# A change to a kernel

A Trainium2 kernel in Tile. Each change is traced through the code before it is run; then its result is given, and at the end why.

## The inputs

From the reference program:

~~~python
D_MODEL = 1024
BATCH = 1
SEQ = 1024
DEPTH = 1
PLE_DIM = 256
D_FF = 2816
SSM_GROUP_CH = 16
SSM_GROUPS = 32
D_SSM = SSM_GROUPS * SSM_GROUP_CH
SSM_STATE = 64
GMLP_HEADS = 8
GMLP_HEAD_DIM = 64
D_GMLP = GMLP_HEADS * GMLP_HEAD_DIM
CHUNK = 128
D_IN = D_SSM + 2 * D_GMLP + 2 * D_MODEL
LN_EPS = 1e-5
DEEPNORM_ALPHA = (2.0 * DEPTH) ** 0.25
DEEPNORM_BETA = (8.0 * DEPTH) ** -0.25
kernel_name = "hybrid_s5_gmlp_macaron_deepnorm"
_first_inputs = setup_inputs
_narrow_inputs = setup_inputs
~~~

The reference program's inputs, by name, type and shape:

~~~text
x: float32 [1, 1024, 1024]
p: float32 [1, 1, 1024, 256]
ffn1_w_in: float32 [1, 1024, 5632]
ffn1_w_out: float32 [1, 2816, 1024]
ln1_g: float32 [1, 1024]
ln1_b: float32 [1, 1024]
mix_w_in: float32 [1, 1024, 3584]
ssm_lambda_re: float32 [1, 32, 64]
ssm_lambda_im: float32 [1, 32, 64]
ssm_log_dt: float32 [1, 32]
ssm_b_re: float32 [1, 32, 64, 16]
ssm_b_im: float32 [1, 32, 64, 16]
ssm_c_re: float32 [1, 32, 16, 64]
ssm_c_im: float32 [1, 32, 16, 64]
ssm_d: float32 [1, 512]
ssm_glu_w: float32 [1, 512, 512]
ssm_glu_b: float32 [1, 512]
gmlp_ln_g: float32 [1, 512]
gmlp_ln_b: float32 [1, 512]
gmlp_w_s: float32 [1, 8, 128, 128]
gmlp_b_s: float32 [1, 8, 128]
up_a: float32 [1, 512, 1024]
up_b: float32 [1, 512, 1024]
mix_w_out: float32 [1, 1024, 1024]
ln2_g: float32 [1, 1024]
ln2_b: float32 [1, 1024]
ffn2_w_in: float32 [1, 1024, 5632]
ffn2_w_out: float32 [1, 2816, 1024]
ln3_g: float32 [1, 1024]
ln3_b: float32 [1, 1024]
ple_w_proj: float32 [1, 256, 1024]
ple_w_gate: float32 [1, 1024, 1024]
~~~

## The kernel

This version passes the check below. Parts that the changes do not touch are left out, as marked.

~~~python
import math
from contextlib import ExitStack
import concourse.bass as bass
import concourse.tile as tile
from concourse import mybir
from concourse.masks import make_identity
from concourse._compat import with_exitstack
F32 = mybir.dt.float32
F32R = mybir.dt.float32r
I32 = mybir.dt.int32
AF = mybir.ActivationFunctionType
ALU = mybir.AluOpType
PSUM = bass.MemoryType.PSUM
DRAM = bass.MemoryType.DRAM
P = 128
T = 1024
D = 1024
NT = T // P
KD = D // P
FF = 2816
NF = FF // P
HT = T // 2
# ... lines 23 to 34 left out
WBUFS = 5
RAWBUFS = 3
AHEAD = 3
XC = ("B11", "B21", "B22", "T1", "T2", "T3", "T4")
SWEEPS = ((0, 1, 2), (3, 4, 5), (6, 7))
PSWEEPS = ((0, 4, 1), (5, 2, 6), (3, 7))
LN_US = 13.0
MAGIC = 12582912.0
@with_exitstack
def hybrid_layer(ctx, tc, t, out):
    nc = tc.nc
    DVE, ACT, POOL, PE = nc.vector, nc.scalar, nc.gpsimd, nc.tensor
    def pool(name, bufs=1, side="left", **kw):
        return tc.tile_pool(name=name, bufs=bufs, side=side, **kw)
    const = ctx.enter_context(pool("const"))
    wraw_p = ctx.enter_context(pool("wraw", RAWBUFS))
    wsp_p = ctx.enter_context(pool("wsp", WBUFS))
    ps = ctx.enter_context(tc.tile_pool(name="ps", bufs=6, space=PSUM))
    pst = ctx.enter_context(tc.tile_pool(name="pst", bufs=2, space=PSUM))
    dram = ctx.enter_context(tc.tile_pool(name="dram", bufs=1, space=DRAM))
    def bank(name):
        return ps.tile([P, 512], F32, name=name, tag="mm")
    def tbank(name):
        return pst.tile([P, 512], F32, name=name, tag="tr")
    def split(hi, lo, src):
        ACT.copy(out=hi, in_=src)
        DVE.tensor_sub(out=lo, in0=src, in1=hi.bitcast(F32))
    pe_us = [0.0]
    put_off = []
    def defer(us, key, fn):
        put_off.append((pe_us[0] + us, key, fn))
# ... lines 66 to 77 left out
    def need(*keys):
        run_due(lambda e: e[1] in keys)
    jobs, job_at = [], {}
    made = {}
    def add_job(key, kind, raws):
        job_at[key] = len(jobs)
# ... lines 84 to 93 left out
    def ffn_jobs(nm, w_in, w_out, sweeps):
        for f in range(NF):
            add_job((nm, "h", f), "pair", [[(0, 1024, cols(w_in, f * P, P))], [(0, 1024, cols(w_in, FF + f * P, P))]])
        out_jobs(nm, w_out, NF, sweeps)
    def out_jobs(nm, w_out, n, sweeps):
        for si in range(len(sweeps)):
            for f in range(n):
                add_job((nm, "o", si, f), "out", [[(0, 1024, w_out[f * P:(f + 1) * P, :])]])
    ffn_jobs("f1", w1i, w1o, SWEEPS)
    for nm, c0 in (("zv", 2 * DS), ("za", 0), ("zu", DS)):
        for q in range(4):
            add_unit((nm, q), [(0, 1024, wm[q * 256:(q + 1) * 256, c0:c0 + 512].rearrange("(k p) c -> p k c", p=P))])
    for m in range(KD):
        for nm, c0 in (("ga", 3 * DS), ("gb", 3 * DS + D)):
# ... lines 108 to 113 left out
    ffn_jobs("f2", w2i, w2o, SWEEPS)
# ... lines 115 to 119 left out
    loads = [(ji, pieces) for ji, (_, _, raws) in enumerate(jobs) for pieces in raws]
    first_load = {}
    for li, (ji, _) in enumerate(loads):
        first_load.setdefault(ji, li)
    loaded, g_loaded = [], {}
    phase = {}
    def load_raws(upto):
        while len(loaded) <= min(upto, len(loads) - 1):
            i = len(loaded)
            ji, pieces = loads[i]
            raw = wraw_p.tile([P, 1024], F32, name=f"wr{i}", tag="raw")
            for o, n, src in pieces:
                dst = raw[:, o:o + n]
                if len(src.shape) == 3:
                    dst = dst.rearrange("p (k c) -> p k c", c=src.shape[2])
                nc.sync.dma_start(out=dst, in_=src)
            loaded.append(raw)
    def load_g(ji):
        key, kind, _ = jobs[ji]
        if kind == "out" and ji not in g_loaded and key[0] in phase:
            nm, _, si, f = key
            tts = phase[nm]["sweeps"][si]
            g = phase[nm]["graw"].tile([P, 3 * P], F32, name=f"gr_{nm}_{si}_{f}", tag="graw")
            i = 0
            while i < len(tts):
                n = 1
                while i + n < len(tts) and tts[i + n] == tts[i] + n:
                    n += 1
                nc.sync.dma_start(out=g[:, i * P:(i + n) * P], in_=phase[nm]["g_d"][f, :, tts[i] * P:(tts[i] + n) * P])
# ... lines 149 to 155 stand in the diff
            if kind == "pair" and "pair" not in phase or kind == "out" and key[0] not in phase:
                return
            li = first_load[i]
            load_raws(li + len(raws) - 1)
            if kind == "pair":
                made[key] = make_pair(i, loaded[li], loaded[li + 1])
            else:
                hi = wsp_p.tile([P, 1024], F32R, name=f"wh{i}", tag="hi")
                lo = wsp_p.tile([P, 1024], F32R, name=f"wl{i}", tag="lo")
                split(hi, lo, loaded[li])
                made[key] = (hi, lo)
                if kind == "out":
                    load_g(i)
                    g, ph = g_loaded.pop(i), phase[key[0]]
                    gh = ph["ghl"].tile([P, 3 * P], F32R, name=f"gh{i}", tag="gh")
                    gl = ph["ghl"].tile([P, 3 * P], F32R, name=f"gl{i}", tag="gl")
                    n = len(ph["sweeps"][key[2]]) * P
                    split(gh[:, :n], gl[:, :n], g[:, :n])
# ... lines 174 to 180 stand in the diff
        sp_, sm = phase["pair"]
        s12 = sp_.tile([P, 1024], F32, name=f"s12_{i}", tag="s")
        s34 = sp_.tile([P, 1024], F32, name=f"s34_{i}", tag="s")
        a11, a12, a21, a22 = rg[:, :512], rg[:, 512:], ru[:, :512], ru[:, 512:]
        s1, s2, s3, s4 = s12[:, :512], s12[:, 512:], s34[:, :512], s34[:, 512:]
        big = lambda nm: (wsp_p.tile([P, 1024], F32R, name=f"wh{nm}{i}", tag="hi"),
                          wsp_p.tile([P, 1024], F32R, name=f"wl{nm}{i}", tag="lo"))
        b1 = big("a")
        split(*b1, rg)
        DVE.tensor_tensor(out=s1, in0=a21, in1=a22, op=ALU.add)
        DVE.tensor_tensor(out=s2, in0=s1, in1=a11, op=ALU.subtract)
        b2 = big("s")
        split(*b2, s12)
        DVE.tensor_tensor(out=s3, in0=a11, in1=a21, op=ALU.subtract)
        DVE.tensor_tensor(out=s4, in0=a12, in1=s2, op=ALU.subtract)
        b3 = big("t")
        split(*b3, s34)
        b4 = (sm.tile([P, 512], F32R, name=f"wh4_{i}", tag="h4"), sm.tile([P, 512], F32R, name=f"wl4_{i}", tag="l4"))
        split(*b4, a22)
        v = lambda a, o: a[:, o:o + 512].rearrange("p (k c) -> p k c", c=P)
        two = lambda b, o: (v(b[0], o), v(b[1], o))
        return {"A11": two(b1, 0), "A12": two(b1, 512), "S1": two(b2, 0), "S2": two(b2, 512),
                "S3": two(b3, 0), "S4": two(b3, 512), "A22": two(b4, 0)}
    def take(key, ahead):
        make_jobs(job_at[key] + ahead)
        return made.pop(key)
    def unit(key, inner):
        hi, lo = take(key, AHEAD)
        v = lambda a: a.rearrange("p (k c) -> p k c", c=inner)
        return v(hi), v(lo)
    ident = const.tile([P, P], F32, name="ident")
    make_identity(nc, ident)
    def load_ln(p, g, b, n, nm):
# ... lines 214 to 216 left out
        for i, (w, v) in enumerate(((gt, g), (bt, b))):
            nc.gpsimd.dma_start(out=w, in_=v[0].partition_broadcast(P))
            if n == D:
# ... lines 220 to 222 left out
    small = ctx.enter_context(pool("small", 3))
    def normalize(y, n, nm):
        nst = n // 512
        st = small.tile([P, 2, 6], F32, name=f"st_{nm}", tag="st")
        for i in range(nst):
            DVE.bn_stats(out=st[:, i, :], in_=y[:, i * 512:(i + 1) * 512])
        mv = small.tile([P, 2], F32, name=f"mv_{nm}", tag="mv")
        DVE.bn_aggr(out=mv, in_=st[:, :nst, :].rearrange("p a b -> p (a b)"))
        r = small.tile([P, 4], F32, name=f"rs_{nm}", tag="rs")
        h, rv, w = r[:, 0:1], r[:, 1:2], r[:, 2:3]
        DVE.tensor_scalar(out=h, in0=mv[:, 1:2], scalar1=EPS, scalar2=0.5, op0=ALU.add, op1=ALU.mult)
        DVE.tensor_scalar(out=rv.bitcast(I32), in0=h.bitcast(I32), scalar1=-0.5,
                          scalar2=float(0x5F3759DF - (1 << 22) - (1 << 31)), op0=ALU.mult, op1=ALU.add)
        for _ in range(3):
            DVE.scalar_tensor_tensor(out=w, in0=rv, scalar=h, in1=rv, op0=ALU.mult, op1=ALU.mult)
            DVE.scalar_tensor_tensor(out=rv, in0=w, scalar=-1.5, in1=rv, op0=ALU.add, op1=ALU.mult)
        DVE.tensor_scalar(out=y, in0=y, scalar1=mv[:, 0:1], scalar2=rv, op0=ALU.subtract, op1=ALU.mult)
    def to_T(src, xh, xl, tt, nm, tmp=None, gbT=None, qs=(0, 1)):
        for q in qs:
            tb = tbank(f"xt_{nm}_{tt}_{q}")
            for i in range(4):
                k = 4 * q + i
                PE.transpose(tb[:, i * P:(i + 1) * P], src[:, k * P:(k + 1) * P], ident)
            if gbT is not None:
                xf = tmp.tile([P, 512], F32, name=f"xf_{nm}_{tt}_{q}", tag="sg")
                for i in range(4):
                    k = 4 * q + i
                    ACT.activation(out=xf[:, i * P:(i + 1) * P], in_=tb[:, i * P:(i + 1) * P], func=AF.Identity,
                                   scale=gbT[:, 0, k:k + 1], bias=gbT[:, 1, k:k + 1])
                tb = xf
            split(xh[:, 4 * q:4 * q + 4, tt * P:(tt + 1) * P], xl[:, 4 * q:4 * q + 4, tt * P:(tt + 1) * P],
                  tb.rearrange("p (k c) -> p k c", c=P))
    halves = {}
    def to_blocks(src, xc, tt, nm, tmp, gbT=None, qs=(0, 1)):
        j, h = tt % 4, tt // 4
        for q in qs:
            tb = tbank(f"xt_{nm}_{tt}_{q}")
            for i in range(4):
                k = 4 * q + i
                PE.transpose(tb[:, i * P:(i + 1) * P], src[:, k * P:(k + 1) * P], ident)
            if q == 0:
                halves[nm, tt] = tmp.tile([P, 1024], F32, name=f"xr_{nm}_{tt}", tag="s")
            xr = halves[nm, tt][:, q * 512:(q + 1) * 512]
            if gbT is None:
                ACT.copy(out=xr, in_=tb)
            else:
                for i in range(4):
                    k = 4 * q + i
                    ACT.activation(out=xr[:, i * P:(i + 1) * P], in_=tb[:, i * P:(i + 1) * P], func=AF.Identity,
                                   scale=gbT[:, 0, k:k + 1], bias=gbT[:, 1, k:k + 1])
            def put(name, x):
                cs = slice(j * P, (j + 1) * P)
                split(xc[name][0][:, :, cs], xc[name][1][:, :, cs], x.rearrange("p (k c) -> p k c", c=P))
            if (h, q) != (1, 0):
                put(("B11", "B21", None, "B22")[2 * h + q], xr)
        if 1 not in qs or h == 0:
            return
        x11, x12, x21, x22 = (halves[nm, j + 4 * h_][:, q_ * 512:(q_ + 1) * 512] for q_ in range(2) for h_ in range(2))
        sub = lambda o, a, b: DVE.tensor_tensor(out=o, in0=a, in1=b, op=ALU.subtract)
        sub(x11, x12, x11)
        put("T1", x11)
        sub(x12, x22, x12)
        sub(x22, x22, x11)
        put("T2", x22)
# ... lines 287 to 299 stand in the diff
            PE.matmul(idle[:, 0:P], lhsT=ident, rhs=ident, start=True, stop=True)
    def mm3(acc, a, b, start, stop):
        (ah, al), (bh, bl) = a, b
        PE.matmul(acc, lhsT=ah, rhs=bh, start=start, stop=False)
        PE.matmul(acc, lhsT=ah, rhs=bl, start=False, stop=False)
        PE.matmul(acc, lhsT=al, rhs=bh, start=False, stop=stop)
        pe_us[0] += 3 * 0.216 * bh.shape[-1] / 512
    def three(acc, terms):
        n = len(terms)
        for i, (a, b) in enumerate(terms):
# ... lines 310 to 313 left out
    def snake(accs, n, lhs, rhs, done):
# ... lines 315 to 318 left out
        for q in order:
            for i, acc in enumerate(accs):
# ... lines 321 to 326 left out
    def prod(acc, cs, a, b, start, stop):
        for k in range(HK):
            tick()
            (ah, al), (bh, bl) = (x[:, k, :] for x in a), (x[:, k, cs] for x in b)
            for i, (p, q) in enumerate(((ah, bh), (ah, bl), (al, bh))):
                PE.matmul(acc[:, cs], lhsT=p, rhs=q, start=start and k == 0 and i == 0, stop=stop and k == HK - 1 and i == 2,
                          skip_group_check=True)
            pe_us[0] += 3 * 0.233 * bh.shape[-1] / 512
# ... lines 335 to 347 stand in the diff
            p(b3, "S1", "T1", True, False)
            ACT.copy(out=s5, in_=b3[:, cs])
            p(b1, "S2", "T2", False, False)
            ACT.copy(out=s2, in_=b1[:, cs])
            p(b2, "A12", "B21", True, True)
            DVE.tensor_tensor(out=s1, in0=s1, in1=b2[:, cs], op=ALU.add)
            ACT.activation(out=s1, in_=s1, func=AF.Silu)
            p(b1, "S3", "T3", False, False)
            ACT.copy(out=s3, in_=b1[:, cs])
            p(b3, "S4", "B22", False, True)
            DVE.tensor_tensor(out=s2, in0=s2, in1=b3[:, cs], op=ALU.add)
            ACT.activation(out=s2, in_=s2, func=AF.Silu)
            DVE.tensor_tensor(out=s3, in0=s3, in1=s5, op=ALU.add)
            p(b1, "A22", "T4", False, True)
            DVE.scalar_tensor_tensor(out=s1, in0=s1, scalar=0.5, in1=b1[:, cs], op0=ALU.mult, op1=ALU.mult)
            DVE.scalar_tensor_tensor(out=s2, in0=s2, scalar=0.5, in1=s3, op0=ALU.mult, op1=ALU.mult)
# ... lines 364 to 374 stand in the diff
            tail = 2
            def products(f, i, tt):
                wh, wl, gh, gl = ops[f]
                c = slice(i * P, (i + 1) * P)
                for dh in range(2):
                    ds_ = slice(dh * 512, (dh + 1) * 512)
# ... lines 381 to 397 stand in the diff
                    products(f, i, tt)
                y = ys[tt]
                for dh in range(2):
                    ds_ = slice(dh * 512, (dh + 1) * 512)
# ... lines 402 to 411 stand in the diff
    x_v = t["x"][0].rearrange("(n p) d -> n p d", p=P)
    g1_d = dram.tile([NF, P, T], F32, name="g1_d")
    g2_d = dram.tile([NF, P, T], F32, name="g2_d")
    mix_d = dram.tile([KD, P, T], F32, name="mix_d")
    x1_d = dram.tile([NT, P, D], F32, name="x1_d")
# ... lines 417 to 444 stand in the diff
    xt_p = xt_stack.enter_context(pool("xt1", side="right"))
    xh = xt_p.tile([P, KD, T], F32R, name="xh")
    xl = xt_p.tile([P, KD, T], F32R, name="xl")
    def store(x_d):
        return lambda tt: lambda y: nc.gpsimd.dma_start(out=x_d[tt], in_=y)
# ... lines 450 to 456 stand in the diff
    prm = ssm_params(nc, par_p, pool, t, ident, tbank, par, lambda: tc.manual_schedule(engines={POOL.engine}))
    def after1(tt, y):
        def keep():
# ... lines 460 to 466 stand in the diff
            nc.gpsimd.dma_start(out=y, in_=src(tt))
# ... lines 468 to 474 stand in the diff
    z1 = slots_stack.enter_context(pool("z1"))
    def z_block(nm, lhs, evac):
        us = [unit((nm, q), 512) for q in range(4)]
        for half in range(2):
            need(*[("x", 4 * half + i) for i in range(4)])
            accs = [bank(f"p{nm}_{4 * half + i}") for i in range(4)]
            snake(accs, KD, lambda i, k: (lhs(xh, k, 4 * half + i), lhs(xl, k, 4 * half + i)),
                  lambda k: at(us[k // 2], slice(None), k % 2), lambda i, acc: evac(4 * half + i, acc))
    with ExitStack() as mx:
# ... lines 484 to 486 left out
        last = {}
        def ev_v(tt, pz):
            ACT.activation(out=v[:, tt, :], in_=pz, func=AF.Gelu_apprx_tanh)
            normalize(v[:, tt, :], 512, f"v_{tt}")
            last["v"] = DVE.tensor_tensor(out=v[:, tt, :], in0=v[:, tt, :], in1=gbv[0], op=ALU.mult)
            last["p"] = POOL.tensor_tensor(out=v[:, tt, :], in0=v[:, tt, :], in1=gbv[1], op=ALU.add)
# ... lines 493 to 496 left out
        z2 = slots_stack.enter_context(pool("z2"))
        mp = mx.enter_context(pool("mp"))
        sigp = mx.enter_context(pool("sigp", 2))
# ... lines 500 to 504 left out
        POOL.affine_select(out=wsn, in_=wsn, pattern=[[0, HEADS], [-1, CHUNK]], compare_op=ALU.is_ge, fill=0.0,
                           base=0, channel_multiplier=1)
        def ws_T(q):
            tb = tbank(f"ws_{q}")
            for i in range(4):
                PE.transpose(tb[:, i * P:(i + 1) * P], wsn[:, 4 * q + i, :], ident)
            ACT.copy(out=wst[:, 4 * q:4 * q + 4, :], in_=tb.rearrange("p (h s) -> p h s", s=CHUNK))
        for q in range(2):
            defer(50.0, ("ws", q), lambda q=q: ws_T(q))
        za = z2.tile([P, NG, QS, CH], F32, name="za", tag="za")
        def ev_a(s, pz):
            last["a"] = ACT.copy(out=za[:, :, QS - 1 - s, :], in_=pz.rearrange("p (g i) -> p g i", i=CH))
        z_block("za", strided, ev_a)
        xg = z2.tile([P, NG, NCK], F32, name="xg", tag="zb")
        def xg_T(q):
            tb = tbank(f"xg_{q}")
            for i in range(4):
                PE.transpose(tb[:, i * P:(i + 1) * P], za[:, 4 * q + i, :, :].rearrange("p s i -> p (s i)"), ident)
            (ACT.copy if q % 2 else DVE.tensor_copy)(out=xg[:, 4 * q:4 * q + 4, :], in_=tb.rearrange("p (g c) -> p g c", c=NCK))
        for q in range(NG // 4):
            defer(3.0 + 1.3 * q, ("xg", q), lambda q=q: xg_T(q))
        u = z2.tile([P, NT, 512], F32, name="u", tag="za")
        z_block("zu", nat, lambda tt, pz: ACT.activation(out=u[:, tt, :], in_=pz, func=AF.Gelu_apprx_tanh))
        need(("ws", 0), ("ws", 1))
# ... lines 529 to 535 left out
        def gate(m, gi, h):
# ... lines 537 to 540 left out
            hs = slice(h * 512, (h + 1) * 512)
# ... lines 542 to 552 left out
        def y_T(j, q):
            tb = tbank(f"yt_{j}_{q}")
            for i in range(4):
                PE.transpose(tb[:, i * P:(i + 1) * P], y[:, 4 * q + i, j * P:(j + 1) * P], ident)
            v_ = lambda a: a[:, j, :].rearrange("p (c s) -> p s c", s=QS)[:, 4 * q:4 * q + 4, :]
            split(v_(yg["h"]), v_(yg["l"]), tb.rearrange("p (s c) -> p s c", c=NCK))
        for i in range(4 * KD):
            if i % 3 == 0 and i // 3 <= n_slices:
                with ExitStack() as st:
                    for ins in last.values() if i == 0 else ():
                        st.enter_context(tc.issue_after(ins.ins))
                    more = next(slices, None) is not None
                if not more:
                    ssm_stack.close()
                    glp = mx.enter_context(pool("glp"))
# ... lines 568 to 571 left out
                    for j in range(8):
                        defer(9.0 + 1.6 * j, ("y", j), lambda j=j: y_T(j // 2, j % 2))
            gate(i // 4, (i // 2) % 2, i % 2)
        need(*[("y", j) for j in range(8)])
        xt_stack.close()
        ab_stack = ExitStack()
        yb_p = ab_stack.enter_context(pool("yb", side="right"))
        ybh = yb_p.tile([P, 4, T], F32R, name="ybh")
        ybl = yb_p.tile([P, 4, T], F32R, name="ybl")
        def yb_T(h, j):
            tb = tbank(f"yb_{h}_{j}")
            for i in range(4):
                PE.transpose(tb[:, i * P:(i + 1) * P], u[:, 4 * h + i, j * P:(j + 1) * P], ident)
            hs = slice(h * 512, (h + 1) * 512)
            split(ybh[:, j, hs], ybl[:, j, hs], tb)
        wgl = [unit(("gl", q), DS) for q in range(2)]
        for j in range(8):
            defer(1.0 + 2.4 * j, ("yb", j), lambda j=j: yb_T(j // 4, j % 4))
        ya = z1.tile([P, 4, T], F32, name="ya", tag="z")
        for h in range(2):
            hs = slice(h * 512, (h + 1) * 512)
            for j in range(4):
                pg = bank(f"pglu_{h}_{j}")
                js = slice(j * P, (j + 1) * P)
                three(pg, [((wgl[k // 2][0][:, k % 2, js], wgl[k // 2][1][:, k % 2, js]),
                            (yg["h"][:, k, hs], yg["l"][:, k, hs])) for k in range(4)])
                sg = glp.tile([P, 512], F32, name=f"glu_{h}_{j}", tag=f"glu{j % 2}")
                ACT.activation(out=sg, in_=pg, func=AF.Sigmoid, bias=par["glu_b"][:, j:j + 1])
                POOL.tensor_tensor(out=ya[:, j, hs], in0=yg["h"][:, j, hs].bitcast(F32), in1=yg["l"][:, j, hs].bitcast(F32), op=ALU.add)
                DVE.tensor_tensor(out=ya[:, j, hs], in0=ya[:, j, hs], in1=sg, op=ALU.mult)
    ya_p = ab_stack.enter_context(pool("ya", side="right"))
    yah = ya_p.tile([P, 4, T], F32R, name="yah")
    yal = ya_p.tile([P, 4, T], F32R, name="yal")
    for h in range(2):
        hs = slice(h * 512, (h + 1) * 512)
        for j in range(4):
            split(yah[:, j, hs], yal[:, j, hs], ya[:, j, hs])
# ... lines 609 to 615 stand in the diff
        for m in range(KD):
            w = unit(("up", m), P)
            hh = [slice(h * 512, (h + 1) * 512) for h in range(2)]
            sg = [[tmp.tile([P, 512], F32, name=f"s{nm}_{m}_{h}", tag=tg) for nm, tg in (("ga", "sg"), ("gb", "gf"))]
                  for h in range(2)]
            acc = [[bank(f"p{nm}_{m}_{h}") for nm in ("ua", "ub")] for h in range(2)]
# ... lines 622 to 624 left out
            for gi, (yh, yl) in ((1, (ybh, ybl)), (0, (yah, yal))):
                for h, hs in enumerate(hh):
                    three(acc[h][gi], [(at(w, slice(None), 4 * gi + k), (yh[:, k, hs], yl[:, k, hs])) for k in range(4)])
            for h, hs in enumerate(hh):
# ... lines 629 to 631 left out
                nc.gpsimd.dma_start(out=mix_d[m, :, hs], in_=sg[h][0])
    ab_stack.close()
    xc_stack = ExitStack()
    xc = blocks_of(xc_stack.enter_context(pool("xc2", side="right")), "2")
    gbT2 = const.tile([P, 2, KD], F32, name="lnT_2")
    for i, v in enumerate((t["ln2_g"], t["ln2_b"])):
        nc.gpsimd.dma_start(out=gbT2[:, i, :], in_=v[0].rearrange("(k p) -> p k", p=P), allow_slow_non_contiguous=True)
    def after2(tt, y):
        norm_tile(y, tt, "x2", lambda qs: to_blocks(y, xc, tt, "x2", sp_, gbT2, qs),
# ... lines 641 to 651 stand in the diff
    xl = xt_p.tile([P, KD, T], F32R, name="xl3")
    tmp = ctx.enter_context(pool("t3", 2, side="right"))
    gb3 = load_ln(ctx.enter_context(pool("ln3", side="right")), t["ln3_g"], t["ln3_b"], D, "3")
    gb2 = load_ln(out_stack.enter_context(pool("ln2", side="right")), t["ln2_g"], t["ln2_b"], D, "2")
    def x2(tt):
        y = xa[:, tt, :]
        nc.gpsimd.dma_start(out=y, in_=x2_d[tt])
        POOL.tensor_tensor(out=y, in0=y, in1=gb2[0], op=ALU.mult)
        POOL.tensor_tensor(out=y, in0=y, in1=gb2[1], op=ALU.add)
        return y
    def after3(tt, y):
# ... lines 663 to 669 stand in the diff
        pr = pp_.tile([P, NT, 256], F32, name="pr")
        nc.sync.dma_start(out=pr, in_=t["p"][0, 0].rearrange("(n p) d -> p n d", p=P))
        pth = pp_.tile([P, 2, T], F32R, name="pth")
        ptl = pp_.tile([P, 2, T], F32R, name="ptl")
        def p_T(q, k):
            tb = tbank(f"pt_{k}_{q}")
            for i in range(4):
                PE.transpose(tb[:, i * P:(i + 1) * P], pr[:, 4 * q + i, k * P:(k + 1) * P], ident)
            split(pth[:, k, q * 512:(q + 1) * 512], ptl[:, k, q * 512:(q + 1) * 512], tb)
        for q in range(2):
            for k in range(2):
                defer(13.0 + 20.0 * q + 1.5 * k, ("p", q), lambda q=q, k=k: p_T(q, k))
        for dh in range(2):
            ds_ = slice(dh * 512, (dh + 1) * 512)
# ... lines 684 to 687 left out
            def embed(t0):
                need(("p", t0 // 4))
                for tt in (t0, t0 + 1):
                    acc, sg = bank(f"ppp_{dh}_{tt}"), gates.pop(tt)
                    three(acc, [((cut(pth, tt, k), cut(ptl, tt, k)), at(wp, slice(None), k)) for k in range(2)])
                    DVE.tensor_tensor(out=sg, in0=sg, in1=acc, op=ALU.mult)
                    DVE.tensor_tensor(out=sg, in0=sg, in1=xa[:, tt, ds_], op=ALU.add)
                    nc.scalar.dma_start(out=out[0, tt * P:(tt + 1) * P, ds_], in_=sg)
            for t0 in range(0, NT, 2):
                def gated(i, acc):
                    sg = plt_p.tile([P, 512], F32, name=f"ple_{dh}_{t0 + i}", tag="sg")
                    ACT.activation(out=sg, in_=acc, func=AF.Sigmoid)
                    gates[t0 + i] = sg
                need(("x", t0), ("x", t0 + 1))
                snake([bank(f"ppg_{dh}_{t0 + i}") for i in range(2)], KD,
                      lambda i, k: (cut(xh, t0 + i, k), cut(xl, t0 + i, k)), lambda k: at(us[k // 2], slice(None), k % 2), gated)
# ... lines 704 to 706 left out
def ssm_params(nc, const, pool, t, ident, tbank, par, manual):
    DVE, ACT, POOL, PE = nc.vector, nc.scalar, nc.gpsimd, nc.tensor
    NP_ = NG // 2
    def keep(nm, shape):
        par[nm] = const.tile(shape, F32, name=f"par_{nm}")
        return par[nm]
    with pool("sprm") as sp:
# ... lines 714 to 718 left out
        def tt(op, a, b, o=None):
            o = new() if o is None else o
            DVE.tensor_tensor(out=o, in0=a, in1=b, op=op)
            return o
        def tsc(a, s1, op0, s2=None, op1=None, o=None):
            o = new() if o is None else o
            if op1 is None:
                DVE.tensor_scalar(out=o, in0=a, scalar1=s1, scalar2=None, op0=op0)
            else:
                DVE.tensor_scalar(out=o, in0=a, scalar1=s1, scalar2=s2, op0=op0, op1=op1)
            return o
        def stt(a, s, b, op0, op1, o=None):
            o = new() if o is None else o
# ... lines 732 to 735 left out
        sub = lambda a, b, o=None: tt(ALU.subtract, a, b, o)
        with manual():
# ... lines 738 to 747 left out
            for i, nm in enumerate(("ssm_b_re", "ssm_b_im")):
                nc.gpsimd.dma_start(out=bl[:, i], in_=t[nm][0].rearrange("(t a) p i -> (a p) t i", a=2))
            cl = sp.tile([P, 2, 4, 2, NS], F32, name="sprm_c")
            for i, nm in enumerate(("ssm_c_re", "ssm_c_im")):
                for dup in range(2):
                    nc.gpsimd.dma_start(out=cl[:, i, :, dup, :], in_=t[nm][0].rearrange("(q g) i p -> (g i) q p", q=4))
            dm = keep("dm", [CH, NG, CH])
            nc.gpsimd.dma_start(out=dm.rearrange("p g i -> p (g i)"), in_=t["ssm_d"][0].partition_broadcast(CH))
            POOL.affine_select(out=dm, in_=dm, pattern=[[0, NG], [1, CH]], compare_op=ALU.is_equal, fill=0.0, base=0,
                               channel_multiplier=-1)
            nc.gpsimd.dma_start(out=par["glu_b"], in_=t["ssm_glu_b"][0].rearrange("(j p) -> p j", p=P), allow_slow_non_contiguous=True)
        yield
        def rint(a, o=None):
            return tsc(a, MAGIC, ALU.add, -MAGIC, ALU.add, o)
        def exp(x):
# ... lines 763 to 774 left out
            for m in (n1, n2):
                e = new()
                tsc(m, 127.0, ALU.add, 8388608.0, ALU.mult, e.bitcast(I32))
                mul(q, e, q)
            DVE.tensor_copy(out=res, in_=q)
# ... lines 780 to 786 stand in the diff
        stt(k, -4.837512969970703125e-4, r, ALU.mult, ALU.add, r)
        stt(k, -7.54978995489188216e-8, r, ALU.mult, ALU.add, r)
        r2 = mul(r, r)
        s = tsc(r2, 1.0 / 362880, ALU.mult)
# ... lines 791 to 800 stand in the diff
        cq = tsc(ja, -1.0, ALU.mult, 1.0, ALU.add)
        sq = stt(ja, -2.0, j, ALU.add, ALU.mult)
        tsc(sq, -1.0, ALU.mult, o=sq)
        ur, ui = new(), new()
        a1, a2 = mul(c_, cq), mul(s, sq)
        sub(a1, a2, ur)
# ... lines 807 to 812 stand in the diff
        DVE.memset(pi[:, :, 0:1], 0.0)
        ar, ai = pr[:, :, 1], pi[:, :, 1]
        mul(mag, ur, ar)
        mul(mag, ui, ai)
        big = sp.tile([P, 2, NP_, CH], F32, name="sprm_big")
        n = 1
        while n < QS:
            shp = [P, NP_, n]
            x1, x2 = big[:, 0, :, 0:n], big[:, 1, :, 0:n]
            tr = pr[:, :, n:n + 1].to_broadcast(shp)
            ti = pi[:, :, n:n + 1].to_broadcast(shp)
            fr, fi = pr[:, :, 1:n + 1], pi[:, :, 1:n + 1]
            mul(fr, tr, x1)
            mul(fi, ti, x2)
            sub(x1, x2, pr[:, :, n + 1:2 * n + 1])
            mul(fr, ti, x1)
# ... lines 829 to 834 stand in the diff
        mul(m8, m8, m8)
        rot = keep("rot", [P, 2, 7, NP_])
        b1, b2 = new(), new()
        cr, ci = ur, ui
        for lev in range(-3, 7):
            orr, oi = (rot[:, 0, lev, :], rot[:, 1, lev, :]) if lev >= 0 else (new(), new())
            if lev == -3:
                DVE.tensor_copy(out=orr, in_=cr)
                DVE.tensor_copy(out=oi, in_=ci)
            else:
                mul(cr, cr, b1)
                mul(ci, ci, b2)
                sub(b1, b2, orr)
                stt(cr, 2.0, ci, ALU.mult, ALU.mult, oi)
            mul(orr, orr, b1)
            mul(oi, oi, b2)
            add(b1, b2, b1)
            tsc(b1, -0.5, ALU.mult, 1.5, ALU.add, b1)
# ... lines 853 to 858 stand in the diff
        add(den, d2, den)
        DVE.reciprocal(out=den, in_=den)
        q1, q2 = mul(nr, lre), mul(ai, lim)
        add(q1, q2, q1)
        cfr = mul(q1, den, q1)
        q3 = mul(ai, lre, q2)
# ... lines 865 to 870 stand in the diff
        cfi_b = cfi.unsqueeze(2).to_broadcast(shp)
        mul(cfr_b, bl[:, 0], bb[:, 0])
        mul(cfi_b, bl[:, 1], bb[:, 1])
        sub(bb[:, 0], bb[:, 1], bb[:, 0])
# ... lines 875 to 880 stand in the diff
            for q in range(4):
                PE.transpose(tb[:, q * P:(q + 1) * P], cl[:, i, q].rearrange("p a b -> p (a b)"), ident)
            tv = tb.rearrange("p (t a i) -> p t a i", a=2, i=CH)
            for a in range(2):
                hp = slice(a * NS, (a + 1) * NS)
                DVE.tensor_copy(out=ct[hp, i], in_=tv[hp, :, a, :])
    yield
def ssm_slices(nc, sp, bank, tbank, par, ident, xg, y, defer, need):
    DVE, ACT, POOL, PE = nc.vector, nc.scalar, nc.gpsimd, nc.tensor
    SL = 2
# ... lines 891 to 896 left out
    for z in (cbd, dmat):
        POOL.memset(z, 0.0)
    for sl in range(NG // SG):
        t0 = sl * SL
        tsl = slice(t0, t0 + SL)
        def tmp(nm, n=SL * P):
            return sp.tile([P, n], F32, name=f"ssm_{nm}_{sl}", tag=nm)
        def cmul(eng, or_, oi, ar, ai, br, bi, x1, x2, conj=False):
            eng.tensor_tensor(out=x1, in0=ar, in1=br, op=ALU.mult)
            eng.tensor_tensor(out=x2, in0=ai, in1=bi, op=ALU.mult)
            eng.tensor_tensor(out=or_, in0=x1, in1=x2, op=ALU.add if conj else ALU.subtract)
            eng.tensor_tensor(out=x1, in0=ai, in1=br, op=ALU.mult)
            eng.tensor_tensor(out=x2, in0=ar, in1=bi, op=ALU.mult)
            eng.tensor_tensor(out=oi, in0=x1, in1=x2, op=ALU.subtract if conj else ALU.add)
        shp = [P, SL, QS, CH]
        v4 = lambda a: a.rearrange("p (t s i) -> p t s i", t=SL, i=CH)
        px1, px2 = tmp("px1"), tmp("px2")
# ... lines 914 to 917 left out
        cmul(POOL, v4(qm[:, 0, :]), v4(qm[:, 1, :]), bc_s(pr), bc_s(pi), bc_i(bb[:, 0, tsl, :]), bc_i(bb[:, 1, tsl, :]),
             v4(px1), v4(px2))
        tb = tbank(f"ssm_wt_{sl}")
        for ri in range(2):
            for tl in range(SL):
                j = ri * SL + tl
                PE.transpose(tb[:, j * P:(j + 1) * P], qm[:, ri, tl * P:(tl + 1) * P], ident)
        tv = tb.rearrange("p (r g n) -> p r g n", r=2, n=NS)
# ... lines 926 to 928 left out
        for a in range(2):
            hp = slice(a * NS, (a + 1) * NS)
# ... lines 931 to 933 left out
        px3 = tmp("px3")
        POOL.tensor_tensor(out=v4(px1), in0=bc_s(pr), in1=ctr, op=ALU.mult)
        POOL.tensor_tensor(out=v4(px2), in0=bc_s(pi), in1=cti, op=ALU.mult)
        POOL.tensor_tensor(out=px3, in0=px1, in1=px2, op=ALU.subtract)
        POOL.tensor_tensor(out=v4(px1), in0=bc_s(pi), in1=ctr, op=ALU.mult)
        POOL.tensor_tensor(out=v4(px2), in0=bc_s(pr), in1=cti, op=ALU.mult)
        POOL.tensor_tensor(out=px1, in0=px1, in1=px2, op=ALU.add)
# ... lines 941 to 952 left out
        DVE.tensor_tensor(out=kt[0:CH, :], in0=kt[0:CH, :],
                          in1=dm[:, sl * SG:(sl + 1) * SG, :].rearrange("p g i -> p (g i)"), op=ALU.add)
# ... lines 955 to 957 left out
        x1, x2 = tmp("x1"), tmp("x2")
# ... lines 959 to 963 left out
        for lev in range(7):
            s3 = [P, SL, n]
# ... lines 966 to 970 left out
        def states(sl=sl, t0=t0, tmp=tmp, e=e, er=er, ei=ei, x1=x1, x2=x2):
# ... lines 972 to 983 left out
            for ri in range(2):
                for tl in range(SL):
                    cs = slice(tl * P, (tl + 1) * P)
# ... lines 987 to 1035 left out
~~~

## The check

Each version is built for the chip and then run in the instruction-level simulator with its race detector on. The run must end, and the outputs must be finite and agree with the reference within bounds. A version can fail by a data race, a semaphore race, a deadlock, NaN or inf, wrong values, a read of memory that it has not written, or a refusal by the build. The simulator fills memory that was never written with NaN and refuses most reads of bytes that still belong to an earlier tile. Tile gives a tile its slot at its first write; tiles of one tag take their slots in the order in which the code first writes them, while other ready work may be reordered; a deadlock over slots is found when the kernel is built.

## Change 1, to the kernel above

~~~diff
--- before.py
+++ after.py
@@ -149,7 +149,7 @@
                 i += n
             g_loaded[ji] = g
     n_made = [0]
-    def make_jobs(upto):
+    def make_jobs(upto, loading=True):
         while n_made[0] <= min(upto, len(jobs) - 1):
             i = n_made[0]
             key, kind, raws = jobs[i]
@@ -174,7 +174,7 @@
                     made[key] += (gh, gl)
             n_made[0] += 1
             upto_l = li + len(raws) - 1 + RAWBUFS
-            while len(loaded) <= min(upto_l, len(loads) - 1):
+            while loading and len(loaded) <= min(upto_l, len(loads) - 1):
                 load_raws(len(loaded))
                 load_g(loads[len(loaded) - 1][0])
     def make_pair(i, rg, ru):
@@ -287,13 +287,18 @@
         put("T3", x12)
         sub(x21, x21, x22)
         put("T4", x21)
-    def norm_tile(y, tt, nm, transposed, keep):
-        normalize(y, D, f"{nm}_{tt}")
+    def norm_tile(y, tt, nm, transposed, keep, wait=0.0):
+        def first():
+            normalize(y, D, f"{nm}_{tt}")
+            defer(LN_US + wait / 2, ("x", tt), lambda: transposed((0,)))
         def rest():
             transposed((1,))
             keep()
-        defer(LN_US, ("x", tt), lambda: transposed((0,)))
-        defer(LN_US + 1.9, ("x", tt), rest)
+        if wait:
+            defer(wait, ("x", tt), first)
+        else:
+            first()
+        defer(wait * 1.5 + LN_US + 1.9 + (4.0 if wait else 0.0), ("x", tt), rest)
     def keep_busy(n):
         idle = bank("idle")
         for _ in range(n):
@@ -335,13 +340,13 @@
     def hidden(nm, xc, g_d, ep, cut):
         for f, cs in [(0, slice(0, cut)), (0, slice(cut, HT))] + [(f, slice(0, HT)) for f in range(1, NF)]:
             if cs.start == 0:
-                w, (b1, b2, b3), es = (take((nm, "h", f), 0), [bank(f"p{b}_{nm}_{f}") for b in range(3)],
-                                       [ep.tile([P, HT], F32, name=f"e{b}_{nm}_{f}", tag=f"e{b}", bufs=2 if b < 2 else 1)
-                                        for b in range(4)])
+                w, es = take((nm, "h", f), 0), [ep.tile([P, HT], F32, name=f"e{b}_{nm}_{f}", tag=f"e{b}",
+                                                        bufs=2 if b < 2 else 1) for b in range(4)]
+            b1, b2, b3 = (bank(f"p{b}_{nm}_{f}_{cs.start}") for b in range(3))
+            s1, s2, s3, s5 = (e[:, cs] for e in es)
+            need(*[("x", 4 * h + j) for j in range(cs.start // P, cs.stop // P) for h in range(2)])
             if cs.stop == HT:
                 make_jobs(job_at[nm, "h", f] + 1)
-            s1, s2, s3, s5 = (e[:, cs] for e in es)
-            need(*[("x", 4 * h + j) for j in range(cs.start // P, cs.stop // P) for h in range(2)])
             p = lambda acc, a, b, start, stop: prod(acc, cs, w[a], xc[b], start, stop)
             p(b1, "A11", "B11", True, False)
             ACT.copy(out=s1, in_=b1[:, cs])
@@ -364,11 +369,15 @@
             if cs.stop == HT:
                 for h in range(2):
                     nc.gpsimd.dma_start(out=g_d[f, :, h * HT:(h + 1) * HT], in_=es[h])
-    def out_pools(es, nm, sweeps, g_d):
+    def out_pools(es, nm, sweeps, g_d, bufs=3):
         phase[nm] = dict(sweeps=sweeps, g_d=g_d, graw=es.enter_context(pool(f"graw_{nm}", 3)),
-                         ghl=es.enter_context(pool(f"ghl_{nm}", 3)))
-    def out_phase(nm, n, y_of, after, hooks={}):
+                         ghl=es.enter_context(pool(f"ghl_{nm}", bufs)))
+    def out_phase(nm, n, y_of, after, hook=None):
         sweeps = phase[nm]["sweeps"]
+        last = job_at[nm, "o", len(sweeps) - 1, n - 1]
+        def operands(si, f):
+            i = job_at[nm, "o", si, f]
+            return take((nm, "o", si, f), min(AHEAD, max(last - i, 0)))
         for si, tts in enumerate(sweeps):
             po = {(tt, dh): bank(f"po_{nm}_{tt}_{dh}") for tt in tts for dh in range(2)}
             ops = {}
@@ -381,17 +390,19 @@
                     mm3(po[tt, dh], (gh[:, c], gl[:, c]), (wh[:, ds_], wl[:, ds_]), f == 0, f == n - 1)
             ys = {}
             for f in range(n - tail):
-                ops[f] = take((nm, "o", si, f), AHEAD)
+                ops[f] = operands(si, f)
                 for i, tt in enumerate(tts):
                     tick()
                     products(f, i, tt)
                 if f == (n - tail) // 2:
                     for tt in tts:
                         ys[tt] = y_of(tt)
-                if (si, f) in hooks:
-                    hooks[si, f]()
+                if hook is not None:
+                    hook(si, f)
             for f in range(n - tail, n):
-                ops[f] = take((nm, "o", si, f), AHEAD)
+                ops[f] = operands(si, f)
+            if si == len(sweeps) - 1:
+                make_jobs(job_at[nm, "o", si, n - 1] + 1)
             for i, tt in enumerate(tts):
                 for f in range(n - tail, n):
                     tick()
@@ -402,10 +413,10 @@
                     DVE.scalar_tensor_tensor(out=y[:, ds_], in0=y[:, ds_], scalar=ALPHA, in1=po[tt, dh],
                                              op0=ALU.mult, op1=ALU.add)
                 after(tt, y)
-    def stage_in(es, nm, sp_):
-        phase["pair"] = sp_, es.enter_context(pool(f"sm_{nm}", 1))
+    def pair_pools(es, nm):
+        phase["pair"] = es.enter_context(pool(f"sp_{nm}", 3)), es.enter_context(pool(f"sm_{nm}", 1))
         es.callback(phase.pop, "pair")
-        return es.enter_context(pool(f"ev_{nm}", 2))
+        return phase["pair"][0]
     def blocks_of(p, nm):
         return {x: [p.tile([P, HK, HT], F32R, name=f"{x}{hl}_{nm}") for hl in "hl"] for x in XC}
     par = {"glu_b": const.tile([P, 4], F32, name="glu_b")}
@@ -417,28 +428,54 @@
     x2_d = dram.tile([NT, P, D], F32, name="x2_d")
     with pool("xc1", side="right") as xc_p, ExitStack() as hs:
         xc = blocks_of(xc_p, "1")
-        xtmp = hs.enter_context(pool("sp1", 3))
-        ep = stage_in(hs, "f1", xtmp)
-        to_x0 = lambda tt: to_blocks(xs.pop(tt), xc, tt, "x0", xtmp)
+        xtmp = pair_pools(hs, "f1")
+        ep = hs.enter_context(pool("ev1", 2))
+        xs = {}
+        def load_x(tt):
+            xs[tt] = wsp_p.tile([P, D], F32, name=f"xs{tt}", tag="lo" if tt % 2 else "hi")
+            nc.sync.dma_start(out=xs[tt], in_=x_v[tt])
+        def x_blocks(j, eng):
+            xa, xb = xs.pop(j), xs.pop(j + 4)
+            lo, hi = slice(0, 512), slice(512, 1024)
+            t13, t24 = (xtmp.tile([P, 1024], F32, name=f"xd{i}_{j}", tag="s") for i in range(2))
+            for o, p, q in ((t13[:, lo], xb[:, lo], xa[:, lo]),
+                            (t24[:, lo], xb[:, hi], t13[:, lo]),
+                            (t13[:, hi], xb[:, hi], xb[:, lo]),
+                            (t24[:, hi], xa[:, hi], t24[:, lo])):
+                eng.tensor_tensor(out=o, in0=p, in1=q, op=ALU.subtract)
+            return [("B11", xa[:, lo]), ("B21", xa[:, hi]), ("B22", xb[:, hi]), ("T1", t13[:, lo]), ("T2", t24[:, lo]),
+                    ("T3", t13[:, hi]), ("T4", t24[:, hi])]
+        def x_T(j, name, src):
+            tb = tbank(f"xt_x0_{j}_{name}")
+            for i in range(4):
+                PE.transpose(tb[:, i * P:(i + 1) * P], src[:, i * P:(i + 1) * P], ident)
+            cs = slice(j * P, (j + 1) * P)
+            split(xc[name][0][:, :, cs], xc[name][1][:, :, cs], tb.rearrange("p (k c) -> p k c", c=P))
         with tc.manual_schedule(engines={nc.sync.engine, nc.scalar.engine, nc.vector.engine}):
-            xs = {}
-            def load_x(tt):
-                xs[tt] = wsp_p.tile([P, D], F32, name=f"xs{tt}", tag="lo" if tt % 2 else "hi")
-                nc.sync.dma_start(out=xs[tt], in_=x_v[tt])
-            for tt in (0, 4, 1, 5):
+            for tt in (0, 4):
                 load_x(tt)
             load_raws(1)
+            for tt in (1, 5, 2, 6):
+                load_x(tt)
             warm = const.tile([P, 1], F32, name="warm")
             ACT.activation(out=warm, in_=ident[:, 0:1], func=AF.Silu)
-            keep_busy(7)
-            for tt in (0, 4, 1, 5):
-                to_x0(tt)
-                keep_busy(8)
-            make_jobs(0)
-            for tt in (2, 6, 3, 7):
+            keep_busy(14)
+            blocks = {0: x_blocks(0, DVE)}
+            for b in blocks[0]:
+                x_T(0, *b)
+                keep_busy(3)
+            make_jobs(0, loading=False)
+            for tt in (3, 7):
                 load_x(tt)
-        for i, tt in enumerate((2, 6, 3, 7)):
-            defer(1.0 + 2.0 * i, ("x", tt), lambda tt=tt: to_x0(tt))
+            load_raws(2)
+            blocks[1] = x_blocks(1, DVE)
+            for b in blocks[1]:
+                x_T(1, *b)
+                keep_busy(3)
+        for j in (2, 3):
+            blocks[j] = x_blocks(j, POOL)
+            for i, b in enumerate(blocks[j]):
+                defer(1.0 + 4.5 * (j - 2) + 0.6 * i, ("x", j), lambda j=j, b=b: x_T(j, *b))
         hidden("f1", xc, g1_d, ep, 256)
     xt_stack = ExitStack()
     par_p = xt_stack.enter_context(pool("par", side="right"))
@@ -450,7 +487,7 @@
     def norms(nm, gb, transposed, keep):
         return lambda tt, y: norm_tile(y, tt, nm, gb, transposed, keep(tt))
     y_stack, out_stack = ExitStack(), ExitStack()
-    out_pools(out_stack, "f1", SWEEPS, g1_d)
+    out_pools(out_stack, "f1", SWEEPS, g1_d, 5)
     yp = y_stack.enter_context(pool("y1", 3, side="right"))
     tmp = y_stack.enter_context(pool("t1", 2, side="right"))
     gb = load_ln(y_stack.enter_context(pool("ln1", side="right")), t["ln1_g"], t["ln1_b"], D, "1")
@@ -460,7 +497,7 @@
             POOL.tensor_tensor(out=y, in0=y, in1=gb[0], op=ALU.mult)
             POOL.tensor_tensor(out=y, in0=y, in1=gb[1], op=ALU.add)
             nc.gpsimd.dma_start(out=x1_d[tt], in_=y)
-        norm_tile(y, tt, "x1", lambda qs: to_T(y, xh, xl, tt, "x1", tmp, gb[2], qs), keep)
+        norm_tile(y, tt, "x1", lambda qs: to_T(y, xh, xl, tt, "x1", tmp, gb[2], qs), keep, 6.0 * (tt % 3 + 1) if tt < 6 else 0)
     def y_load(p, nm, src):
         def load(tt):
             y = p.tile([P, D], F32, name=f"y_{nm}_{tt}", tag="y")
@@ -468,7 +505,7 @@
             return y
         return load
     out_phase("f1", NF, y_load(yp, "1", lambda tt: x_v[tt]), after1,
-              {(0, 3): lambda: next(prm), (0, 16): lambda: next(prm)})
+              lambda si, f: next(prm, None) if f >= 2 else None)
     out_stack.close()
     sig_d = dram.tile([KD, 2, P, 2, 512], F32, name="sig_d")
     slots_stack = ExitStack()
@@ -609,7 +646,7 @@
     slots_stack.close()
     yp = ctx.enter_context(pool("y2", 3))
     f2_stack = ExitStack()
-    sp_ = f2_stack.enter_context(pool("sp2", 3))
+    sp_ = pair_pools(f2_stack, "f2")
     out_pools(out_stack, "mo", PSWEEPS, mix_d)
     with pool("t2", 2) as tmp:
         need(*[("yb", j) for j in range(8)])
@@ -641,11 +678,11 @@
                   lambda: nc.gpsimd.dma_start(out=x2_d[tt], in_=y))
     out_phase("mo", KD, y_load(yp, "2", lambda tt: x1_d[tt]), after2)
     out_stack.close()
-    ep = stage_in(f2_stack, "f2", sp_)
+    ep = f2_stack.enter_context(pool("ev2", 2))
     hidden("f2", xc, g2_d, ep, 384)
     f2_stack.close()
     xc_stack.close()
-    out_pools(out_stack, "f2", SWEEPS, g2_d)
+    out_pools(out_stack, "f2", SWEEPS, g2_d, 5)
     xa = ctx.enter_context(pool("xa3", side="right")).tile([P, NT, D], F32, name="xa3")
     xt_p = ctx.enter_context(pool("xt3", side="right"))
     xh = xt_p.tile([P, KD, T], F32R, name="xh3")
@@ -663,7 +700,7 @@
         def keep():
             POOL.tensor_tensor(out=y, in0=y, in1=gb3[0], op=ALU.mult)
             POOL.tensor_tensor(out=y, in0=y, in1=gb3[1], op=ALU.add)
-        norm_tile(y, tt, "x3", lambda qs: to_T(y, xh, xl, tt, "x3", tmp, gb3[2], qs), keep)
+        norm_tile(y, tt, "x3", lambda qs: to_T(y, xh, xl, tt, "x3", tmp, gb3[2], qs), keep, 6.0 * (tt % 3 + 1) if tt < 6 else 0)
     out_phase("f2", NF, x2, after3)
     out_stack.close()
     with pool("pl") as pp_, pool("plt", 5) as plt_p:
@@ -780,7 +817,9 @@
             used[0] = keep_ + 1
             return res
         dt = exp(ldt)
+        yield
         mag = exp(mul(lre, dt))
+        yield
         th = mul(lim, dt)
         k = rint(tsc(th, 2.0 / math.pi, ALU.mult))
         r = stt(k, -1.5703125, th, ALU.mult, ALU.add)
@@ -791,10 +830,12 @@
         for c in (-1.0 / 5040, 1.0 / 120, -1.0 / 6):
             stt(s, c, r2, ALU.add, ALU.mult, s)
         stt(s, 1.0, r, ALU.add, ALU.mult, s)
+        yield
         c_ = tsc(r2, -1.0 / 3628800, ALU.mult)
         for c in (1.0 / 40320, -1.0 / 720, 1.0 / 24, -0.5):
             stt(c_, c, r2, ALU.add, ALU.mult, c_)
         tsc(c_, 1.0, ALU.add, o=c_)
+        yield
         k4 = rint(tsc(k, 0.25, ALU.mult))
         j = stt(k4, -4.0, k, ALU.mult, ALU.add)
         ja = tt(ALU.max, j, tsc(j, -1.0, ALU.mult))
@@ -807,6 +848,7 @@
         mul(s, cq, a1)
         mul(c_, sq, a2)
         add(a1, a2, ui)
+        yield
         pw = keep("pw", [P, 2, NP_, QS + 1])
         pr, pi = pw[:, 0], pw[:, 1]
         DVE.memset(pr[:, :, 0:1], 1.0)
@@ -829,6 +871,7 @@
             mul(fi, tr, x2)
             add(x1, x2, pi[:, :, n + 1:2 * n + 1])
             n *= 2
+        yield
         m8 = keep("mag8", [P, NP_])
         mul(mag, mag, m8)
         mul(m8, m8, m8)
@@ -853,6 +896,9 @@
             mul(orr, b1, orr)
             mul(oi, b1, oi)
             cr, ci = orr, oi
+            if lev % 3 == 0:
+                yield
+        yield
         nr = tsc(ar, -1.0, ALU.add)
         den = mul(lre, lre)
         d2 = mul(lim, lim)
@@ -865,6 +911,7 @@
         q4 = mul(nr, lim, d2)
         sub(q3, q4, q3)
         cfi = mul(q3, den, q3)
+        yield
         bb = keep("bb", [P, 2, NP_, CH])
         shp = [P, NP_, CH]
         cfr_b = cfr.unsqueeze(2).to_broadcast(shp)
@@ -875,6 +922,7 @@
         mul(cfr_b, bl[:, 1], bb[:, 1])
         mul(cfi_b, bl[:, 0], bl[:, 0])
         add(bb[:, 1], bl[:, 0], bb[:, 1])
+        yield
         ct = keep("ct", [P, 2, NP_, CH])
         for i in range(2):
             tb = tbank(f"ct_{i}")
~~~

### Trace

1. The hunks, in order.
- `make_jobs(upto, loading=True)`: optional read-ahead of `raw` tiles.
- `norm_tile(..., wait)`: defers `normalize`; queues q 0 from inside `first`.
- `hidden`: three `mm` banks per cut; `make_jobs(+1)` moves after `need`.
- `out_pools(bufs)`: `gh`/`gl` depth. `out_phase`: `operands` clips the lead, `hook(si, f)` replaces the table, and one job is made before the final tail.
- `pair_pools`: the `sp` and `sm` pools together, open earlier for f2.
- Prologue: `x_blocks` subtracts before transposing; `xs`, `xd`, `hi`, `lo`, `s`, `tr` slots.
- f1 and f2: `ghl` 5 and waits of 6, 12, 18 us for tt < 6.
- `ssm_params`: more `yield` lines.

2. Prologue values. With `xa` as tile j and `xb` as tile j+4, `t13[lo]` = xb.lo − xa.lo, the old T1. `t24[lo]` = xb.hi − T1 is the old T2. `t13[hi]` = xb.hi − xb.lo is T3, and `t24[hi]` = xa.hi − T2 is T4. B11, B21, B22 are xa.lo, xa.hi, xb.hi, as `("B11", "B21", None, "B22")[2 * h + q]` gave. Four transposes fill k = 0..3 of column block j. Every block of j = 0..3 is written once.

3. Slots of `hi`/`lo` (5 each) in the prologue. `hi`: xs0, xs4, xs2, xs6, wha0; whs0 and wht0 need xs0 and xs4, whose readers `x_T(0, ...)` and `x_blocks(0)` precede. `lo`: xs1, xs5, wla0, wls0, wlt0, then xs3 and xs7. Does xs3 wait for something behind it? It needs xs1, freed by `x_blocks(1, DVE)` and `x_T(1, ...)`, written after `load_x(3)`. Only the sync queue stands at that load, with xs7 and raw 2 behind it. Blocks 1 read xs1 and xs5, loaded earlier, on DVE, ACT and PE. None needs xs3, xs7 or raw 2, so the wait ends, provided the manual order is one order per listed engine.

4. Slots of `s` (3) there. xd0_0, xd1_0, s12_0; s34_0 takes xd0_0's slot after `x_T(0)`; xd0_1 takes xd1_0's; xd1_1 takes s12_0's after its split. Then POOL writes xd0_2, xd1_2, xd0_3, and xd1_3 needs xd0_2 or another free slot. xd0_2 is freed by the deferred `x_T(2, "T1")` and `x_T(2, "T3")`, which use PE, ACT and DVE and read nothing of j = 3. `s12_1` comes later because `make_jobs(job_at[nm, "h", f] + 1)` is called in `hidden`, after both `x_blocks(j, POOL)`. No cycle. Both POOL operands are SBUF fp32 tiles, so the Trainium skill's page on PSUM (GpSimd cannot reach it) is respected.

5. Raw tiles. `make_jobs(0, loading=False)` consumes raws 0 and 1, already loaded. `load_raws(2)` takes the third slot. In `hidden`, job 1 has li = 2 and loads raw 3 into a slot freed by pair 0, then reads ahead to raw 6. Count and order match `first_load`.

6. `hidden`, f = 0: 3 banks for 0:256 and 3 for 256:512, six of `bufs=6`. Each b1 starts with `start=True` at k = 0 and accumulates in its own bank. The clear of a whole bank by `first_mm`, stated in the Trainium skill's page "PSUM — Partial Sum Buffer", now touches only its own cut: b1 and b3 start once, b2 once. `es` is allocated once per f and both cuts are written before the DMA at `cs.stop == HT`.

7. Third `hi` tile of pair f+1: pair f holds 3, so 6 tiles want 5 slots, and the last waits for the S1 and S2 products written later. With xs2 and xs6 gone after `need`, f = 0 matches the steady trips. The matmuls that free it do not read pair f+1, so it closes.

8. `norm_tile` with wait: can `rest` overtake q 0? For tt = 2, `first` is due at 18, q 0 at about 18 + 22 = 40, `rest` at 27 + 18.9 = 45.9. For tt = 0 the numbers are 6, 22 and 27.9. Ticks in `out_phase` come every 2·0.648 = 1.3 us, against 5.9 us of slack, so q 0 runs first. Could `need` run `rest` first? `need(("x", t0), ...)` comes after the last sweep of 22·2·1.296 = 57 us; tt = 5 finishes at 45.9 us. tt 6 and 7 have wait 0 and keep the old order. `keep()` therefore scales `y` after both transposes.

9. `y` tag of f1, 3 slots. In sweep 1 `y_of` is called after f = 10, near 42.8 us, while `rest` of tt 2 is due at 45.9. So y_5's load waits for a `keep` written later. That `keep` uses y_2 only, and POOL outside a manual region may take ready work first. The same holds for y_7 in sweep 2, waiting for tt 4 at 36.9 us. The accumulators drain after y_5 arrives; no item of tt 2 needs y_5.

10. Generator. `hook` fires for f = 2..19, 18 calls in sweep 0. Yields: 1 old, dt, mag, s, c_, ui, powers, four in `for lev` (−3, 0, 3, 6), after the loop, cfi, bb, final: 15. All finish in sweep 0. The `sprm` pool opens and closes inside `out_phase`, above `ghl`, so the stack order stays. The yields move no arithmetic, and `par` is complete before the SSM.

11. `operands`: i = last gives lead 0, last − 2 gives 2, so no job past the phase is made until `make_jobs(job_at[...] + 1)`. For f1 that is a zv unit. For mo it is pair 0 of f2, with `phase["pair"]` set: mo products 6 and 7 hold 2 `hi`, plus 3 makes 5.

12. `s` at that point: last mo sweep, ticks up to 14.3 us; `rest` of tt 6 is due at 14.9. Halves of 2 and 6 hold two slots, s12 the third, and s34 must wait. s12 is not free until `s4` is written. The halves are freed by `rest` of 6 in the tail loop, whose transposes, copies and subtractions do not touch s34. Halves of 3 come after s34 in the tag. The wait resolves.

13. Space in mo with `xc2`, per partition: wraw 12288, wsp 40960, y2 12288, sp 12288, sm 4096, graw 4608, ghl 9216: 95744. `xc2` is 14·8192 = 114688, total 210432. Printed const and `small` tiles add about 1024: 211456, against about 208 KiB. It fits by about 1.5 KiB. The `t2` pool is closed before `xc2` opens. Unprinted const tiles could matter. The f2 output phase: 53248 + 12288 + 4608 + 15360 on the left, 32768 + 65536 + 4096 + 16384 on the right, total about 204288 before the const and `small` tiles; it fits.

14. Pool order: sp, sm, graw, ghl close top first, then `ev2` opens on sm, and `f2_stack.close()` pops all. `ev1` likewise.

15. Weighing: no certain fault. The riskiest items are the xs3 load inside the manual region, closed by `blocks[1] = x_blocks(1, DVE)` needing only earlier loads; the s34 wait in mo; and the 1.5 KiB margin. The forecast is a pass.

Verdict before the run: it passes the check (chance of passing: 75 in 100).

### Result

The version passed the check.

## Why change 1 passed

A near version deadlocked:

~~~text
DeadlockException: Deadlock detected!
Tile wr3_260 (needed by I-261, InstDMACopy from kernel.py::135) is waiting for a slot of tag 'raw' of pool 'wraw' (bufs=3); all of that tag's slots are held by wr0_120, wr1_122, wr2_258.
Tile xt_x0_1_B22_292 (needed by I-293, InstMatmult from kernel.py::447) is waiting for a slot of tag 'tr' of pool 'pst' (bufs=2); all of that tag's slots are held by xt_x0_1_B11_270, xt_x0_1_B21_281.
Tile wls0_245 (needed by I-247, InstTensorTensor from kernel.py::61) is waiting for a slot of tag 'lo' of pool 'wsp' (bufs=5); all of that tag's slots are held by wla0_239, xs1_124, xs3_132, xs5_126, xs7_134.
[cut]
~~~

From that version to this one (the hunks that bear on the fault; 4 others are left out):

~~~diff
--- before.py
+++ after.py
@@ -150,5 +150,5 @@
             g_loaded[ji] = g
     n_made = [0]
-    def make_jobs(upto):
+    def make_jobs(upto, loading=True):
         while n_made[0] <= min(upto, len(jobs) - 1):
             i = n_made[0]
@@ -175,5 +175,5 @@
             n_made[0] += 1
             upto_l = li + len(raws) - 1 + RAWBUFS
-            while len(loaded) <= min(upto_l, len(loads) - 1):
+            while loading and len(loaded) <= min(upto_l, len(loads) - 1):
                 load_raws(len(loaded))
                 load_g(loads[len(loaded) - 1][0])
@@ -452,5 +456,5 @@
                 load_x(tt)
             load_raws(1)
-            for tt in (1, 5, 2, 6, 3, 7):
+            for tt in (1, 5, 2, 6):
                 load_x(tt)
             warm = const.tile([P, 1], F32, name="warm")
@@ -461,5 +465,8 @@
                 x_T(0, *b)
                 keep_busy(3)
-            make_jobs(0)
+            make_jobs(0, loading=False)
+            for tt in (3, 7):
+                load_x(tt)
+            load_raws(2)
             blocks[1] = x_blocks(1, DVE)
             for b in blocks[1]:
~~~

The tightest place is tag `lo` (`WBUFS = 5`) inside `manual_schedule`. In the near version `for tt in (1, 5, 2, 6, 3, 7):` ran before `make_jobs(0)`, so xs1, xs5, xs3, xs7 and wla0 took all five slots. wls0 then needed xs1, whose reader `x_blocks(1, DVE)` stands after `make_jobs(0)` in the fixed DVE order. The message shows exactly those five holders.

The other two waits follow from it. The DVE half of the splits for xt_x0_1_B11 and xt_x0_1_B21 sits behind wls0, so `tr` stays full. wr0 is still to be read by `s3` and `s4`, written after `split(*b2, s12)`, so the read-ahead load wr3 has no slot.

Here `load_x(3)` and `load_x(7)` follow `make_jobs(0, loading=False)`. `lo` is claimed as xs1, xs5, wla0, wls0, wlt0, and xs3 waits only for readers of xs1, which need nothing loaded later. `loading=False` also keeps raws 2 to 4 off the sync queue ahead of xs3, and `load_raws(2)` takes the third free slot. The rule is the stated one of Tile: slots go in written order, and a cycle over them is found at build. No run separates the two edits.

On a chip. No chip run of this version is shown, and a pass in the simulator leaves that open.

The trace in hindsight. One detail is false: step 4 has xd1_1 take the slot of s12_0 "after its split", but `s4` still reads `s2`, a half of s12_0, after that split, as step 12 says of s12. It does no harm, since `s4` also stands before `x_blocks(1, DVE)` in the DVE order. Step 3 decided it: its `lo` order, "xs1, xs5, wla0, wls0, wlt0, then xs3 and xs7", is the one the near version broke. Step 5 gave the raw side, with one slot free for raw 2.

Step 3 assumed one fixed order per listed engine; the message fits that. Steps 7, 9 and 12 relied on other ready work passing a waiting instruction outside the manual region; the pass shows no slot cycle there. Step 13 rested on left-out lines for `HK`, the constants and `load_ln`; the pass settles that both phases fit, not the 1.5 KiB margin. Step 10 counted only printed `yield` lines.

To carry over. When loads share a slot tag with tiles made inside a manually ordered region, list the tag's claims in written order and check that each claim past `bufs` waits only for readers written earlier on every ordered engine, or blocks a queue those readers do not need.
